# Two-layer network of gated feed-forward, mixer and hybrid attention blocks

A Trainium2 kernel in Tile, and a series of changes to it. Each change is traced through the code, then its result is given.

The residual stream stays on chip as eight tiles `self.x[k]` of 128 features by 512 tokens, and each weight or activation is split into a high and a low part that `acc` multiplies in three matmuls per item. The tensor engine accumulates into one-bank PSUM tiles, ScalarE makes copies, squares and table functions, VectorE does the arithmetic, and GpSimd adds squares. In `hybrid`, generators interleave projections with attention work, and `stick` advances a `fill` generator by the counts in `FS` and runs `hooks` that normalise groups and create the `zs` operands of the first three groups. Five output tiles are then formed at full width, the remaining three in two token halves by `project`, and `residual` scales them by an inverse root and adds them to `self.x`. Tile derives the waits from the tiles that instructions read and write, while `Order`, `issue_after` and `keep_in_program_order` fix some issue orders.

## The inputs

The reference program's inputs, by name, type and shape:

~~~text
x: float32 [1, 512, 1024]
norm_ffn1: float32 [2, 1024]
w_ffn1_in: float32 [2, 1024, 5632]
w_ffn1_out: float32 [2, 2816, 1024]
norm_mix: float32 [2, 1024]
w_in: float32 [2, 1024, 5640]
b_forget: float32 [2, 8]
ret_norm: float32 [2, 512]
w_o_ret: float32 [2, 512, 1024]
w_o_fox: float32 [2, 512, 1024]
w_out: float32 [2, 1024, 1024]
norm_ffn2: float32 [2, 1024]
w_ffn2_in: float32 [2, 1024, 5632]
w_ffn2_out: float32 [2, 2816, 1024]
norm_final: float32 [1024]
positions_2: int32 [1, 512]
norm_pre_2: float32 [2, 1024]
w_in_2: float32 [2, 1024, 3488]
attn_sinks_2: float32 [2, 4]
conv_w_2: float32 [2, 3, 256]
conv_b_2: float32 [2, 256]
mla_q_norm_2: float32 [2, 256]
mla_w_uq_2: float32 [2, 256, 384]
mla_kv_norm_2: float32 [2, 128]
mla_w_ukv_2: float32 [2, 128, 512]
group_norm_2: float32 [2, 1024]
w_out_2: float32 [2, 1024, 1024]
norm_post_2: float32 [2, 1024]
~~~

## The kernel

This version passes the check below. Parts that the changes do not touch are left out, as marked.

~~~python
from contextlib import ExitStack
from itertools import islice
import numpy as np
import concourse.bass as bass
import concourse.tile as tile
from concourse import mybir
from concourse._compat import with_exitstack
F32 = mybir.dt.float32
F32R = mybir.dt.float32r
I32 = mybir.dt.int32
AF = mybir.ActivationFunctionType
ALU = mybir.AluOpType
AX = mybir.AxisListType
PSUM = bass.MemoryType.PSUM
P = 128
S = 512
D = 1024
NK = 8
NF = 22
EPS = 1e-6
NEG = -1.0e30
SMALL = {}
def _small_layout():
    off = 0
    def add(name, n):
        nonlocal off
        SMALL[name] = (off, n)
        off += n
    for l in range(2):
        add(f"nf1{l}", 8)
        add(f"nmx{l}", 8)
        add(f"nf2{l}", 8)
        add(f"rn{l}", 4)
        add(f"bf{l}", 8)
    add("nfin", 8)
# ... lines 36 to 45 left out
N_SMALL = _small_layout()
CST = {"ident": (0, 128), "T": (128, 512), "caus": (640, 128), "swa": (768, 256),
       "sadd": (1024, 128), "tri": (1152, 128), "smul": (1280, 128), "negones": (1408, 128)}
N_CST = 1536
WC = 1056
HALVES = (slice(0, 256), slice(256, 512))
WB = 4
def weave(main, fill, ratio):
    acc = 0.0
    for _ in main:
        acc += ratio
        while acc >= 1.0:
            acc -= 1.0
            if next(fill, None) is None:
                acc = -1e9
    drain(fill)
def drain(gen):
    for _ in gen:
        pass
# ... lines 65 to 74 left out
def chain(*gens):
    for g in gens:
        yield from g
class Order:
    def __init__(self, tc, engine):
        self.tc, self.engine, self.last = tc, engine, None
    def __enter__(self):
        self.start = len(self.tc.nc.cur_bb.bb.instructions)
    def __exit__(self, *exc):
        for i in self.tc.nc.cur_bb.bb.instructions[self.start:]:
            if i.engine == self.engine:
                if self.last is not None:
                    self.tc.add_manual_dep(i, self.last.name, mybir.DependencyInfo(mybir.DependencyClass.NoSync, mybir.DependencyReason.DATA),
                                           reason="order")
                self.last = i
        return False
class Net:
    def __init__(self, ctx, tc, a):
        self.tc, self.nc, self.a = tc, tc.nc, a
        nc = self.nc
        en = ctx.enter_context
        self.cp = en(tc.tile_pool(name="const", bufs=1))
        self.xp = en(tc.tile_pool(name="xp", bufs=1))
        self.xgp = en(tc.tile_pool(name="xgp", bufs=16))
        self.wr = en(tc.tile_pool(name="wr", bufs=3))
        self.wh = en(tc.tile_pool(name="wh", bufs=WB))
        self.wl = en(tc.tile_pool(name="wl", bufs=WB))
        self.tp = en(tc.tile_pool(name="tp", bufs=6))
        self.rp = en(tc.tile_pool(name="rp", bufs=1))
        self.sp = en(tc.tile_pool(name="sp", bufs=2))
        self.ps = en(tc.tile_pool(name="ps", bufs=4, space=PSUM))
        cp = self.cp
        self.small = cp.tile([P, N_SMALL], F32, name="small")
        nc.scalar.dma_start(out=self.small, in_=a["small"])
        self.x = [self.xp.tile([P, S], F32, name=f"x{k}", tag=f"x{k}") for k in range(NK)]
        self.onesf = cp.tile([P, P], F32, name="onesf")
        nc.vector.memset(self.onesf, 1.0)
        self.one = self.onesf[:, 0:1]
    def constants(self):
        nc, cp, a = self.nc, self.cp, self.a
        self.identf = cp.tile([P, P], F32, name="identf")
        nc.sync.dma_start(out=self.identf, in_=a["cst"][:, 0:128])
        self.smul = cp.tile([P, P], F32, name="smul")
        o = CST["smul"][0]
        nc.sync.dma_start(out=self.smul, in_=a["cst"][:, o:o + 128])
        self.r = {}
        for nm in ("ident", "T", "caus", "swa", "sadd", "tri", "negones"):
# ... lines 122 to 124 left out
            t = cp.tile([P, n], F32R, name=f"r_{nm}")
            nc.scalar.copy(t, raw[:, :n])
            self.r[nm] = t
    def t(self, name="t"):
        return self.tp.tile([P, S], F32, tag="t", name=name)
    PS_BUFS = {"mm": 3, "s": 2, "tp": 2, "pv": 1}
    def pst(self, tag, name="ps"):
        return self.ps.tile([P, S], F32, tag=tag, bufs=self.PS_BUFS[tag], name=name)
    def mmps(self):
        return self.pst("mm", "mmps")
    def col(self, name, i):
        o, _ = SMALL[name]
        return self.small[:, o + i:o + i + 1]
    def cols(self, name):
        o, n = SMALL[name]
        return self.small[:, o:o + n]
    def weights(self, src, n=1024):
        nc = self.nc
        raw = self.wr.tile([P, WC], F32, tag="raw", name="wraw")
# ... lines 144 to 146 left out
        for i in range(2):
            r = raw[:, i * m:i * m + m]
            hi = self.wh.tile([P, WC // 2], F32R, tag="hi", name="whi")[:, :m]
            nc.scalar.copy(hi, r)
            lo = self.wl.tile([P, WC // 2], F32R, tag="lo", name="wlo")[:, :m]
            nc.vector.tensor_tensor(out=lo, in0=r, in1=hi.bitcast(F32), op=ALU.subtract)
            halves.append((hi, lo))
        def get(c, w):
            hi, lo = halves[c // m]
            c %= m
            return hi[:, c:c + w], lo[:, c:c + w]
        return get
    def acc(self, out, items, start=True, stop=True):
        mm = self.nc.tensor.matmul
        n = len(items)
        for i, (lh, ll, rh, rl) in enumerate(items):
            mm(out, lhsT=lh, rhs=rh, start=start and i == 0, stop=False)
            mm(out, lhsT=lh, rhs=rl, start=False, stop=False)
            mm(out, lhsT=ll, rhs=rh, start=False, stop=stop and i == n - 1)
    def split(self, hi, lo, src):
        self.nc.scalar.copy(hi, src)
        self.nc.vector.tensor_tensor(out=lo, in0=src, in1=hi.bitcast(F32), op=ALU.subtract)
    def split_scaled(self, hi, lo, src, scale):
        self.nc.scalar.activation(hi, src, AF.Copy, scale=scale)
        self.nc.vector.scalar_tensor_tensor(out=lo, in0=src, scalar=scale, in1=hi.bitcast(F32),
                                            op0=ALU.mult, op1=ALU.subtract)
    def rsqrt(self, out, ms, n, times=1.0):
        nc = self.nc
        y = self.sp.tile([P, 16], F32, tag="ny", name="ny")[:, :n]
        b = self.sp.tile([P, 16], F32, tag="nb", name="nb")[:, :n]
        nc.vector.tensor_scalar(out=y.bitcast(I32), in0=ms.bitcast(I32), scalar1=-0.5, scalar2=1597463007.0,
                                op0=ALU.mult, op1=ALU.add)
        nc.vector.tensor_tensor(out=b, in0=y, in1=y, op=ALU.mult)
        nc.vector.tensor_tensor(out=b, in0=b, in1=ms, op=ALU.mult)
        p = self.sp.tile([P, 16], F32, tag="np", name="np")[:, :n]
        nc.vector.tensor_scalar(out=p, in0=b, scalar1=0.375, scalar2=-1.25, op0=ALU.mult, op1=ALU.add)
        nc.vector.tensor_tensor(out=p, in0=p, in1=b, op=ALU.mult)
        nc.vector.scalar_tensor_tensor(out=y, in0=p, scalar=1.875, in1=y, op0=ALU.add, op1=ALU.mult)
        self.newton(out, y, ms, b, times)
    def newton(self, out, y, ms, b, times):
        nc = self.nc
        nc.vector.tensor_tensor(out=b, in0=y, in1=y, op=ALU.mult)
        nc.vector.scalar_tensor_tensor(out=b, in0=b, scalar=-0.5 * times, in1=ms, op0=ALU.mult, op1=ALU.mult)
        nc.vector.scalar_tensor_tensor(out=out, in0=b, scalar=1.5 * times, in1=y, op0=ALU.add, op1=ALU.mult)
    def colsum(self, out, *sqs):
        for i, sq in enumerate(sqs):
            n = sq.shape[-1] // 128
            for j in range(n):
                self.nc.tensor.matmul(out[:, j:j + 1], lhsT=sq[:, 128 * j:128 * j + 128], rhs=self.one,
                                      start=i == 0 and j == 0, stop=i == len(sqs) - 1 and j == n - 1)
    def bcast(self, out_ps, r):
        for j in range(r.shape[-1]):
            self.nc.tensor.transpose(out_ps[:, 128 * j:128 * j + 128], r[:, j:j + 1].to_broadcast([P, P]), self.identf)
    def smallcol(self, tag, n=4):
        return self.sp.tile([P, n], F32, tag=tag, name=tag)
    def norm_begin(self):
        self.xg = []
        self.sq = None
        self.sq2 = None
    def norm_half(self, k, gain, c):
        nc = self.nc
        if c.start == 0:
            self.xg.append(tuple(self.xgp.tile([P, S], F32R, tag="xg", name=n) for n in ("xh", "xl")))
        nc.scalar.activation(self.xg[k][0][:, c], self.x[k][:, c], AF.Copy, scale=gain)
        if k == 0:
            nc.scalar.activation(self.sq[:, c], self.x[k][:, c], AF.Square)
        else:
            q = self.t("sq")[:, c]
            nc.scalar.activation(q, self.x[k][:, c], AF.Square)
            nc.gpsimd.tensor_tensor(out=self.sq[:, c], in0=self.sq[:, c], in1=q, op=ALU.add)
    def norm_half_low(self, k, gain, c):
        hi, lo = self.xg[k]
        return self.nc.vector.scalar_tensor_tensor(out=lo[:, c], in0=self.x[k][:, c], scalar=gain, in1=hi[:, c].bitcast(F32),
                                                   op0=ALU.mult, op1=ALU.subtract)
    def norm_tile(self, k, gain, second=None):
        hi = self.xgp.tile([P, S], F32R, tag="xg", name="xh")
        lo = self.xgp.tile([P, S], F32R, tag="xg", name="xl")
        self.split_scaled(hi, lo, self.x[k], gain)
        self.xg.append((hi, lo))
        self.sq = self.add_square(self.sq, self.x[k])
        if second is not None:
            self.sq2 = self.add_square(self.sq2, self.x[k], scale=second)
    def add_square(self, acc, src, scale=1.0):
        nc = self.nc
        if acc is None:
            acc = self.t("sqa")
            nc.scalar.activation(acc, src, AF.Square, scale=scale)
            return acc
        q = self.t("sq")
        nc.scalar.activation(q, src, AF.Square, scale=scale)
        nc.gpsimd.tensor_tensor(out=acc, in0=acc, in1=q, op=ALU.add)
        return acc
    def rs_from(self, sq, width, tag, times=1.0, cs=None, table=None):
        nc = self.nc
        if cs is None:
            cs = self.pst("tp", "cs")
        sqs = sq if isinstance(sq, list) else [sq]
        n = sqs[0].shape[-1] // 128
        self.colsum(cs, *sqs)
        ms = self.smallcol("ms")[:, :n]
        nc.vector.tensor_scalar(out=ms, in0=cs[:, 0:n], scalar1=1.0 / width, scalar2=EPS, op0=ALU.mult, op1=ALU.add)
        r = self.smallcol(tag)[:, :n]
        if table is None:
            self.rsqrt(r, ms, n, times)
        else:
            y, b = self.smallcol("gy")[:, :n], self.smallcol("gb")[:, :n]
            table(nc.scalar.activation(y, ms, AF.Ln))
            table(nc.scalar.activation(y, y, AF.Exp, scale=-0.5))
            self.newton(r, y, ms, b, times)
        return r
    def bc_sbuf(self, r, tag="rsb", pool=None, tile_of=None, bank="pv"):
        b = self.pst(bank, "bc")
        self.bcast(b, r)
        t = tile_of() if tile_of else (pool or self.rp).tile([P, S], F32, tag=tag, name=tag)
        self.nc.scalar.copy(t, b)
        return t
    def norm_end(self):
        self.rs = self.rs_from(self.sq, D, "rs")
        self.rsb = self.bc_sbuf(self.rs)
    def items(self, w, xs, base=0):
        return [w(base + 128 * k, 128) + xs[k] for k in range(len(xs))]
    def proj(self, src, xs=None, w=None):
        w = w or self.weights(src)
        ps = self.mmps()
        self.acc(ps, self.items(w, xs or self.xg))
        return ps
    def ffn(self, w_in, w_out, next_gain, last=False, first=False):
        nc = self.nc
        with self.tc.tile_pool(name="ffn", bufs=1) as up:
# ... lines 276 to 286 left out
            for i in range(NF):
                pa = self.proj(w_in[2 * i], xg, w0 if i == 0 else None)
                pb = self.proj(w_in[2 * i + 1], xg)
                if i == 0:
                    if first:
# ... lines 292 to 297 left out
                t2 = self.t("t2")
                nc.vector.tensor_tensor(out=t2, in0=pb, in1=rsb, op=ALU.mult)
                nc.vector.tensor_tensor(out=t2, in0=t1, in1=t2, op=ALU.mult)
                hi = up.tile([P, S], F32R, tag="u", bufs=2 * NF, name="uh")
                lo = up.tile([P, S], F32R, tag="u", bufs=2 * NF, name="ul")
                self.split(hi, lo, t2)
                us.append((hi, lo))
            if last:
                self.norm2_begin()
            else:
                self.norm_begin()
            n = 0
            for m in range(8):
# ... lines 311 to 317 left out
                if last:
                    self.norm_tile(m, self.gfp[:, m:m + 1], self.col("nfin", m))
                else:
                    self.norm_tile(m, next_gain(m))
    def scale_rows(self, t, r, on_act):
        if on_act:
            self.nc.scalar.activation(t, t, AF.Copy, scale=r)
        else:
            self.nc.vector.tensor_scalar(out=t, in0=t, scalar1=r, scalar2=None, op0=ALU.mult)
    def softmax(self, ps, t, scale, bias=None):
        nc = self.nc
        mx = self.sp.tile([P, 1], F32, tag="mx", bufs=4, name="mx")
        if bias is not None:
            nc.vector.tensor_tensor_reduce(out=t, in0=ps, in1=bias, scale=1.0, scalar=-3.0e38, op0=ALU.add, op1=ALU.max, accum_out=mx)
            src = t
        else:
            nc.vector.tensor_reduce(out=mx, in_=ps, axis=AX.X, op=ALU.max)
            src = ps
        sm = self.sp.tile([P, 1], F32, tag="sm", bufs=4, name="sm")
        nc.vector.tensor_scalar(out=mx, in0=mx, scalar1=-scale, scalar2=None, op0=ALU.mult)
        nc.scalar.activation(t, src, AF.Exp, bias=mx, scale=scale, accum_out=sm)
        nc.vector.reciprocal(out=sm, in_=sm)
        self.scale_rows(t, sm, bias is None)
    def causal_pair(self, q_of, k_of, v_of, scale, bias, prob, ptile, evac):
        nc = self.nc
        mm = nc.tensor.matmul
        T = {}
        def place(e, i):
            key, o = ((("a", e), 0), (("m",), 256 * e), (("a", e), 128), (("b", e), 0))[i]
            if key not in T:
                T[key] = prob()
            return T[key][:, o:o + 128 * (i + 1)]
        def logits(i):
# ... lines 351 to 361 left out
            for e in range(2):
                self.softmax(sc[e], place(e, i), scale, None if bias is None else bias[e][:, :n])
        def bank(kb, half, pv):
            qs = [i for i in (2 * half, 2 * half + 1) if i >= kb]
# ... lines 366 to 386 left out
    def mix(self, l, next_gain):
# ... lines 388 to 390 left out
        C = {"rq": 0, "rk": 4, "rg": 8, "fq": 12, "fk": 16, "gr": 20, "gf": 28}
        with self.tc.tile_pool(name="mix", bufs=1) as mp:
            BUFS = {"A": 10, "c": 2, "v": 8, "qk": 10, "pt": 8, "raw": 8, "gt": 4}
            def mt(tag, dt=F32R, name=None):
                return mp.tile([P, S], dt, tag=tag, bufs=BUFS[tag], name=name or tag)
            def tok(src, n, banks, tts):
                ws = [self.weights(src[c][:, :4 * n], 4 * n) for c in range(2)]
                for tt in tts:
                    for k in range(NK):
                        sl = slice(128 * tt, 128 * tt + 128)
                        self.acc(banks[tt], [(xg[k][0][:, sl], xg[k][1][:, sl]) + ws[k // 4](n * (k % 4), n)],
                                 start=k == 0, stop=k == NK - 1)
            def v_evac(res, banks, half, rs):
                for tt in range(4):
                    c = slice(256 * half, 256 * half + 256)
                    self.split_scaled(res[tt][0][:, c], res[tt][1][:, c], banks[tt][:, 0:256], rs[:, tt:tt + 1])
            def pair_banks():
                b = [self.mmps(), self.mmps()]
                return [b[tt // 2][:, 256 * (tt % 2):256 * (tt % 2) + 256] for tt in range(4)]
# ... lines 410 to 415 left out
            z = self.sp.tile([P, 4, 8], F32, tag="ffz", name="ffz")
            e = self.sp.tile([P, 4, 8], F32, tag="ffe", name="ffe")
# ... lines 418 to 433 left out
            T = self.r["T"]
# ... lines 435 to 447 left out
            rcs = self.sp.tile([P, 16], F32, tag="rcs", name="rcs")
# ... lines 449 to 490 left out
            def ret_gate(h):
                ps = self.proj(w[C["rg"] + h], xg)
                g = self.t("g")
                nc.vector.tensor_tensor(out=g, in0=ps, in1=rsb, op=ALU.mult)
                th = self.t("th")
                nc.scalar.activation(th, g, AF.Tanh, scale=0.5)
                nc.vector.scalar_tensor_tensor(out=g, in0=th, scalar=1.0, in1=g, op0=ALU.add, op1=ALU.mult)
                nc.vector.scalar_tensor_tensor(out=raw[h], in0=raw[h], scalar=self.col(f"rn{l}", h), in1=g, op0=ALU.mult, op1=ALU.mult)
                yield 1
            def ret_norm():
                rr = self.smallcol("rr", 16)
                self.rsqrt(rr, rcs, 16)
                nc.vector.tensor_scalar(out=rr, in0=rr, scalar1=0.5, scalar2=None, op0=ALU.mult)
                for h in range(4):
                    b = self.pst("tp", "rbc")
                    self.bcast(b, rr[:, 4 * h:4 * h + 4])
                    nc.vector.tensor_tensor(out=raw[h], in0=raw[h], in1=b, op=ALU.mult)
                yield 1
            fv = []
            def fv_proj(half):
                if not fv:
                    fv.extend((mt("v"), mt("v")) for _ in range(4))
                fb = pair_banks()
                tok(a["mix_v"][l][2 + half], 256, fb, range(4))
                yield 1
                v_evac(fv, fb, half, rs)
                yield 1
# ... lines 518 to 542 left out
                def rows(e):
                    return slice(64 * e, 64 * e + 64)
                def evac(half, pv):
                    for e in range(2):
                        nc.scalar.copy(yt[p][rows(e), 256 * half:256 * half + 256], pv[rows(e), 256 * e:256 * e + 256])
# ... lines 548 to 553 left out
            def gate(nm, m, tile_of):
                ps = self.proj(w[C[nm] + m], xg)
                g = tile_of()
                nc.vector.tensor_tensor(out=g, in0=ps, in1=rsb, op=ALU.mult)
                nc.scalar.activation(g, g, AF.Tanh, scale=0.5)
                gates[nm, m] = g
                yield 1
# ... lines 561 to 617 left out
    def trig(self, cos, sin, ang):
        nc = self.nc
        nc.scalar.activation(cos, ang, AF.Abs)
        nc.vector.tensor_scalar(out=cos, in0=cos, scalar1=-1.0, scalar2=float(np.pi / 2), op0=ALU.mult, op1=ALU.add)
        nc.scalar.activation(cos, cos, AF.Sin)
        nc.scalar.activation(sin, ang, AF.Sin)
    def rope_tables(self, hp):
        nc, a = self.nc, self.a
        frq = hp.tile([P, 18], F32, name="frq")
# ... lines 627 to 629 left out
        self.cosq = hp.tile([P, S], F32, name="cosq")
        self.sinq = hp.tile([P, S], F32, name="sinq")
# ... lines 632 to 634 left out
        self.reduce_angle(ang, lambda dt, n: self.tp.tile([P, S], dt, tag="t", name=n))
        self.trig(self.cosq, self.sinq, ang)
        nc.vector.tensor_scalar(out=self.sinq, in0=self.sinq, scalar1=frq[:, 17:18], scalar2=None, op0=ALU.mult)
        pc = hp.tile([P, 4], I32, name="pc")
        nc.sync.dma_start(out=pc, in_=a["posc"])
        pf = hp.tile([P, 4], F32, name="pf")
        nc.vector.tensor_copy(pf, pc)
        self.cosk = hp.tile([P, 4, 16], F32, name="cosk")
        self.sink = hp.tile([P, 4, 16], F32, name="sink")
        nc.vector.tensor_tensor(out=self.sink, in0=pf.unsqueeze(2).to_broadcast([P, 4, 16]),
                                in1=frq[:, 0:16].unsqueeze(1).to_broadcast([P, 4, 16]), op=ALU.mult)
        self.reduce_angle(self.sink, lambda dt, n: self.tp.tile([P, S], dt, tag="t", name=n)[:, :64].rearrange("p (j c) -> p j c", j=4))
        self.trig(self.cosk, self.sink, self.sink)
    def hybrid(self, l, hp, rbp, out):
# ... lines 649 to 653 left out
        C = {"cq": 0, "ckv": 2, "aq": 3, "ak": 5, "dq": 6, "dk": 8, "bb": 10, "bc": 12, "bx": 14, "gate": 16}
        BUFS = {"qk": 13, "v": 10, "y": 8, "pt": 4, "pr": 8}
        def ht(tag, dt=F32R, name=None):
            return hp.tile([P, S], dt, tag=tag, bufs=BUFS[tag], name=name or tag)
# ... lines 658 to 674 left out
        if l == 0:
            rs0 = self.rs_from(self.sq, D, "rs0")
            cs = self.pst("tp", "cs1")
            self.colsum(cs, self.sq2)
            ms = self.smallcol("ms")
            nc.vector.tensor_tensor(out=ms, in0=rs0, in1=rs0, op=ALU.mult)
            nc.vector.scalar_tensor_tensor(out=ms, in0=cs[:, 0:4], scalar=1.0 / D, in1=ms, op0=ALU.mult, op1=ALU.mult)
            nc.vector.tensor_scalar(out=ms, in0=ms, scalar1=EPS, scalar2=None, op0=ALU.add)
            rs = self.smallcol("rs")
            self.rsqrt(rs, ms, 4)
            nc.vector.tensor_tensor(out=rs, in0=rs, in1=rs0, op=ALU.mult)
            rsb = self.bc_sbuf(rs)
        else:
            self.norm_end()
            rs, rsb = self.rs, self.rsb
# ... lines 690 to 722 left out
        self.colsum(cs[:, 4:8], sqkv)
        r2 = self.smallcol("r2")
        nc.vector.tensor_tensor(out=r2, in0=rs, in1=rs, op=ALU.mult)
        ms = self.smallcol("ms8", 8)
        for i, width in enumerate((256, 128)):
            nc.vector.scalar_tensor_tensor(out=ms[:, 4 * i:4 * i + 4], in0=cs[:, 4 * i:4 * i + 4], scalar=1.0 / width, in1=r2,
                                           op0=ALU.mult, op1=ALU.mult)
        nc.vector.tensor_scalar(out=ms, in0=ms, scalar1=EPS, scalar2=None, op0=ALU.add)
        rl = self.smallcol("rl", 8)
        self.rsqrt(rl, ms, 8)
        for i in range(2):
            nc.vector.tensor_tensor(out=rl[:, 4 * i:4 * i + 4], in0=rl[:, 4 * i:4 * i + 4], in1=rs, op=ALU.mult)
# ... lines 735 to 738 left out
        def gate(i):
            ps = self.proj(w[C["gate"] + i], xg)
            g = self.t("g")
            nc.vector.tensor_tensor(out=g, in0=ps, in1=rsb, op=ALU.mult)
            th = self.t("th")
            tanhs.append(nc.scalar.activation(th, g, AF.Tanh, scale=0.5))
            y[i] = ht("y", F32)
            nc.vector.scalar_tensor_tensor(out=y[i], in0=th, scalar=1.0, in1=g, op0=ALU.add, op1=ALU.mult)
            yield 1
        zs = {}
        def residual_norm():
            rs0b = self.bc_sbuf(rs0, "rsb2", rbp)
            yield 1
            for m in range(NK):
                self.tc.keep_in_program_order(nc.vector.scalar_tensor_tensor(
                    out=self.x[m], in0=self.x[m], scalar=self.col("nfin", m), in1=rs0b, op0=ALU.mult, op1=ALU.mult))
                yield 1
        def group(gi, ts, bank="tp"):
            sqs = []
            for t in ts:
                q = self.t("gsq")
                nc.scalar.activation(q, t, AF.Square)
                sqs.append(q)
            gated(gi, ts)
            b = self.pst(bank, "gbc")
            r = self.rs_from(sqs, 256, "gr", 0.5, b, table if gi else None)
            yield 1
            self.bcast(b, r)
            for i in (2 * gi, 2 * gi + 1):
                nc.vector.tensor_tensor(out=y[i], in0=y[i], in1=b, op=ALU.mult)
            yield 1
        def gated(gi, ts):
            for i, t in enumerate(ts):
                i += 2 * gi
                nc.vector.scalar_tensor_tensor(out=y[i], in0=t, scalar=self.col(f"ngrp{l}", i), in1=y[i], op0=ALU.mult, op1=ALU.mult)
        def operand(gi, tag):
            for i in (2 * gi, 2 * gi + 1):
                zs[i] = ht(tag, F32R, "zh"), ht(tag, F32R, "zl")
                self.split(*zs[i], y[i])
            yield 1
        def scaled(src, scale):
            ps = self.proj(src, xg)
            t = self.t("pq")
            if scale == 1.0:
                nc.vector.tensor_tensor(out=t, in0=ps, in1=rsb, op=ALU.mult)
            else:
                nc.vector.scalar_tensor_tensor(out=t, in0=ps, scalar=scale, in1=rsb, op0=ALU.mult, op1=ALU.mult)
            hi, lo = ht("qk"), ht("qk")
            self.split(hi, lo, t)
            return hi, lo
        aq = [scaled(w[C["aq"] + j], 1.0) for j in range(2)]
        akh, akl = scaled(w[C["ak"]], 1.0)
        sk = self.cols(f"snk{l}")
        sk8 = self.smallcol("sk8")
        nc.vector.tensor_scalar(out=sk8, in0=sk, scalar1=8.0, scalar2=None, op0=ALU.mult)
        def swa():
            ya = hp.tile([P, 2, S], F32, tag="dq0", bufs=1, name="ya")
            for i in range(4):
                n = 256 if i else 128
                qs = slice(128 * i, 128 * i + 128)
                ks = slice(128 * (i + 1) - n, 128 * (i + 1))
                prs = []
                for g in range(2):
# ... lines 802 to 809 left out
                    mx = self.sp.tile([P, 2], F32, tag="amx", bufs=4, name="amx")
                    sm = self.sp.tile([P, 2], F32, tag="asm", bufs=4, name="asm")
                    es = self.sp.tile([P, 2], F32, tag="aes", bufs=4, name="aes")
# ... lines 813 to 816 left out
                    for j in range(2):
                        nc.scalar.activation(pr[:, 256 * j:256 * j + n], sc[:, 256 * j:256 * j + n], AF.Exp, bias=mx[:, j:j + 1],
                                             scale=0.125, accum_out=sm[:, j:j + 1])
                    nc.vector.tensor_tensor(out=es, in0=mx, in1=sk[:, 2 * g:2 * g + 2], op=ALU.add)
                    nc.scalar.activation(es, es, AF.Exp)
                    nc.vector.tensor_tensor(out=sm, in0=sm, in1=es, op=ALU.add)
                    nc.vector.reciprocal(out=sm, in_=sm)
# ... lines 824 to 897 left out
            def rows(e):
                return slice(64 * e, 64 * e + 64)
            def evac(half, pv):
                for e in range(2):
                    nc.scalar.copy(yt[rows(e), 256 * half:256 * half + 256], pv[rows(e), 256 * e:256 * e + 256])
            def v_of(kb):
                c = 256 * (kb % 2) + 128 * p
                hi, lo = mla["v"][kb // 2]
                return hi[:, c:c + 128], lo[:, c:c + 128]
# ... lines 907 to 912 left out
        def stick_pad():
            for i in range(2):
                v = hp.tile([P, 2, S], F32R, tag=f"dq{i}", bufs=1, name="dq")
                for e in range(2):
                    nc.gpsimd.memset(v[64 - 64 * e:128 - 64 * e, e].bitcast(F32), 0.0)
                qpad.append(v)
# ... lines 919 to 928 left out
        def stick_key(p):
            def evac(ps):
                t = self.t("pq")
                nc.vector.tensor_tensor(out=t, in0=ps, in1=rsb, op=ALU.mult)
                dqk["k", p] = ht("qk"), ht("qk")
                self.split(*dqk["k", p], t)
            return steps(w[C["dk"] + p], evac)
        def stick_query(p):
            def evac(ps):
                t = dqk["q", p] = self.t("pq")
                nc.vector.scalar_tensor_tensor(out=t, in0=ps, scalar=0.125, in1=rsb, op0=ALU.mult, op1=ALU.mult)
            return steps(w[C["dq"] + p], evac)
        def stick_pads(p):
            for e in range(2):
                bs = slice(64 * e, 64 * e + 64)
                self.split(qpad[0][bs, e], qpad[1][bs, e], dqk["q", p][bs])
            yield 1
        yd = [None, None]
        nl, zs_, pvs, hl = {}, {}, {}, {}
        def both(t, w):
            return t.rearrange("p (e c) -> p e c", e=2)[:, :, 256 - w:]
        def width(half, kb):
            return 128 * (2 * half + 2 - max(2 * half, kb))
        def stick_logits(u):
# ... lines 953 to 963 left out
            t = hp.tile([P, S], F32, tag="lk", bufs=2, name="lk")
            t3 = both(t, w_)
            nc.scalar.activation(t3, z3, AF.Abs)
            table(nc.scalar.activation(t3, t3, AF.Exp, scale=-1.0))
            table(nc.scalar.activation(t3, t3, AF.Ln, bias=self.one))
            nc.vector.scalar_tensor_tensor(out=t3, in0=z3, scalar=0.0, in1=t3, op0=ALU.max, op1=ALU.add)
            nl[u] = ht("pr"), ht("pr")
            self.split(both(nl[u][0], w_), both(nl[u][1], w_), t3)
        def stick_probs(u):
# ... lines 973 to 985 left out
            t3 = both(t, w_)
            table(nc.scalar.activation(t3, z3, AF.Exp))
            hl[u] = both(ht("pt"), w_), both(ht("pt"), w_)
            self.split(*hl[u], t3)
        def stick_values(u):
            p, half, kb = u
            if yd[p] is None:
                yd[p] = ht("v", F32, "yd")
            c = 256 * (kb % 2) + 128 * p
# ... lines 995 to 1001 left out
            if kb == 2 * half:
                mm(p3[:, :, 0:128], lhsT=vh, rhs=h3[:, :, 0:128], start=False, stop=False)
                mm(p3[:, :, 128:], lhsT=vh, rhs=h3[:, :, 128:], start=False, stop=False)
            else:
                mm(p3, lhsT=vh, rhs=h3, start=top, stop=False)
            mm(p3, lhsT=vh, rhs=l3, start=False, stop=False)
# ... lines 1008 to 1012 left out
        def stick(fills, hooks):
# ... lines 1014 to 1016 left out
            for i in range(n + 2):
                for g in hooks.get(i, ()):
                    drain(g)
                for stage in range(3):
                    with order:
                        if stage == 0 and i < n:
                            stick_logits(units[i])
                        if stage == 2 and 2 <= i:
                            stick_values(units[i - 2])
                        if stage == 1 and 1 <= i <= n:
                            stick_probs(units[i - 1])
                    with order:
                        for _ in range(fills[i][stage]):
                            next(fill, None)
                        while stage == 0 and i == n // 2 - 1 and ("q", 1) not in dqk:
                            next(fill)
                    if stage == 0 and i == n // 2 - 1:
                        drain(stick_pads(1))
        H1, NFULL = 10, 5
        ZT = ['s', 's', 'tp'] + ['s', 'tp'] * 5
        NC, R1 = 2, 1.2
        FS = [(2, 2, 1)] * 5 + [(2, 2, 2)] * 4 + [(1, 1, 1)] * 3 + [(2, 2, 0)] * 2
        yb = []
        def conv(i):
            u, t = self.t("cu"), ht("v", F32, "yb")
            cw = [self.col(f"cw{l}", 2 * j + i) for j in range(3)]
            def one(ps):
                nc.vector.tensor_tensor(out=u, in0=ps, in1=rsb, op=ALU.mult)
                nc.vector.tensor_tensor(out=u, in0=u, in1=rsb, op=ALU.mult)
            def two(ps):
                nc.vector.tensor_tensor(out=u, in0=ps, in1=u, op=ALU.mult)
                nc.vector.tensor_scalar(out=t, in0=u, scalar1=cw[2], scalar2=None, op0=ALU.mult)
                nc.vector.scalar_tensor_tensor(out=t[:, 1:], in0=u[:, :511], scalar=cw[1], in1=t[:, 1:], op0=ALU.mult, op1=ALU.add)
                nc.vector.scalar_tensor_tensor(out=t[:, 2:], in0=u[:, :510], scalar=cw[0], in1=t[:, 2:], op0=ALU.mult, op1=ALU.add)
            def three(ps):
                nc.vector.tensor_tensor(out=u, in0=ps, in1=rsb, op=ALU.mult)
                nc.vector.scalar_tensor_tensor(out=t, in0=t, scalar=self.col(f"cb{l}", i), in1=u, op0=ALU.add, op1=ALU.mult)
                yb.append(t)
            return [steps(w[C[nm] + i], f) for nm, f in (("bc", one), ("bx", two), ("bb", three))]
        pre = []
        def set_table():
            with ExitStack() as st:
                for i in tanhs:
                    st.enter_context(self.tc.issue_after(i.ins))
                pre.append(nc.scalar.preload_act_table_set("natural_log_exp_and_others"))
            yield 1
        def table(i):
            self.tc.add_manual_dep(i.ins, pre[0].ins.name, mybir.DependencyInfo(mybir.DependencyClass.NoSync, mybir.DependencyReason.DATA),
                                   reason="table set")
        rn = residual_norm() if l == 0 else iter(())
        rn0 = [islice(rn, 1)] if l == 0 else []
        drain(chain(gate(0), gate(1)))
        weave(swa(), chain(mla_values(), mla_rope(), mla_query(0), mla_query(1), gate(4), gate(5), gate(6), gate(7), gate(2), gate(3), *rn0), 0.6)
        drain(set_table())
        stick_pad()
        weave(mla_attn(0), chain(stick_key(0), stick_query(0), stick_pads(0)), 2.0)
        c0 = conv(0)
        weave(mla_attn(1), ahead(c0[:NC]), R1)
        os_, outs, wts = {}, {}, {}
        early = (0, 1, 4, 5, 2, 3)
        def out_tile(m):
            os_[m] = ht("y", F32, "o")
# ... lines 1079 to 1090 left out
        def out_square(m, c):
            q = ht("v", F32, "sq")[:, c]
            nc.scalar.activation(q, os_[m][:, c], AF.Square)
            return q
        fill = ahead([*c0[NC:], stick_key(1), stick_query(1), *conv(1), out_early()])
        hooks = {}
        for i, g in ((2, group(2, yc, "mm")), (3, operand(0, "qk")), (4, operand(2, "qk")), (H1, group(1, yb, "mm")), (H1, operand(1, "v"))):
            hooks.setdefault(i, []).append(g)
        stick(FS, hooks)
        drain(fill)
        sqs = []
        for t in yd:
            q = self.t("gsq")
            nc.scalar.activation(q, t, AF.Square)
            sqs.append(q)
        gated(3, yd)
        drain(operand(3, "pr"))
        out2 = {}
        for m in range(2):
            out2[m] = self.pst("s", "wo2")
            self.acc(out2[m], [wts[m](128 * k, 128) + zs[k] for k in (6, 7)])
        bp = self.pst("pv", "gb")
        self.bcast(bp, self.rs_from(sqs, 256, "gr", 0.5, bp, table))
        b = ht("pt", F32, "gb")
        nc.scalar.copy(b, bp)
        for i in (6, 7):
            nc.vector.tensor_tensor(out=y[i], in0=y[i], in1=b, op=ALU.mult)
        drain(operand(3, "pr"))
        sq = None
        for m in range(NFULL):
            out_tile(m)
            if m < 2:
                nc.vector.tensor_tensor(out=os_[m], in0=out2[m], in1=b, op=ALU.mult)
                nc.vector.tensor_tensor(out=os_[m], in0=outs[m], in1=os_[m], op=ALU.add)
            else:
                wt = self.weights(a["hyb_out"][l][m])
                ps = self.pst("tp" if m < 4 else "mm", "wo")
                self.acc(ps, [wt(128 * k, 128) + zs[k] for k in early + (6, 7)])
                nc.scalar.copy(os_[m], ps)
                drain(islice(rn, 8 if m == NFULL - 1 else 2))
            q = out_square(m, slice(0, S))
            if sq is None:
                sq = q
            else:
                nc.gpsimd.tensor_tensor(out=sq, in0=sq, in1=q, op=ALU.add)
        for m in range(NFULL, 8):
            out_tile(m)
        if l == 0:
            self.norm_begin()
            self.sq = ht("v", F32, "sqh")
        pin = self.tc.keep_in_program_order
        wts = {}
        def project(c, sqs, order):
            sqs.append(sq[:, c])
            for n, m in enumerate(order):
                if c.start == 0 or m < 6:
                    wts[m] = self.weights(a["hyb_out"][l][m])
                ps = self.mmps()[:, 0:256]
                self.acc(ps, [wts[m](128 * k, 128) + tuple(v[:, c] for v in zs[k]) for k in range(8)])
                nc.scalar.copy(os_[m][:, c], ps)
                q = out_square(m, c)
                if n < len(order) - 2:
                    nc.gpsimd.tensor_tensor(out=sqs[0], in0=sqs[0], in1=q, op=ALU.add)
                else:
                    sqs.append(q)
                yield 1
        def residual(c, sqs):
            pb = self.pst("pv", "pb")[:, 0:256]
            self.bcast(pb, self.rs_from(sqs, D, "rsp", table=table))
            yield 1
            for n in range(NK + 2):
                if n < NK:
                    o = os_[n][:, c]
                    pin(nc.vector.scalar_tensor_tensor(out=o, in0=o, scalar=self.col(f"npost{l}", n), in1=pb, op0=ALU.mult, op1=ALU.mult))
                if 1 <= n <= NK:
                    k = n - 1
                    x = self.x[k][:, c]
                    pin(nc.vector.tensor_tensor(out=x, in0=x, in1=os_[k][:, c], op=ALU.add))
                    if l == 0:
                        self.norm_half(k, self.col("npre1", k), c)
                    else:
                        nc.sync.dma_start(out=out[k][:, c], in_=x)
                if l == 0 and n >= 2:
                    k = n - 2
                    pin(self.norm_half_low(k, self.col("npre1", k), c))
                yield 1
        first_sqs, second_sqs = [], []
        drain(project(HALVES[0], first_sqs, list(range(NFULL, 8))))
        drain(project(HALVES[1], second_sqs, [6, 7] + list(range(NFULL, 6))))
        drain(residual(HALVES[0], first_sqs))
        drain(residual(HALVES[1], second_sqs))
    def norm2_begin(self):
        nc = self.nc
        self.norm_begin()
        self.gfp = self.cp.tile([P, 8], F32, name="gfp")
        nc.vector.tensor_tensor(out=self.gfp, in0=self.cols("nfin"), in1=self.cols("npre0"), op=ALU.mult)
@with_exitstack
def tile_kernel(ctx: ExitStack, tc: tile.TileContext, a: dict, out: bass.AP):
# ... lines 1189 to 1193 left out
    with tc.tile_pool(name="hyb", bufs=1) as hp, tc.tile_pool(name="rbp", bufs=2) as rbp:
# ... lines 1195 to 1197 left out
def _pack(w):
    *b, k, m = w.shape
    w = w.reshape(*b, k // P, P, m // P, P)
    n = len(b)
    return np.ascontiguousarray(w.transpose(*range(n), n + 2, n + 1, n, n + 3)).reshape(*b, m // P, P, k)
def _pack_ffn_in(w):
    p = _pack(w)
    f = p.shape[1] // 2
    return np.ascontiguousarray(np.stack([p[:, :f], p[:, f:]], axis=2)).reshape(p.shape)
def _pack_ffn_out(w):
    p = _pack(w).reshape(2, 8, P, NF, P).transpose(0, 1, 3, 2, 4).reshape(2, NF, 8, P, P)
    return np.ascontiguousarray(p.transpose(0, 1, 3, 2, 4)).reshape(2, NF, P, 1024)
def _rope_table():
    half = 64
    inv = np.power(10000.0, -np.arange(0, 128, 2).astype(np.float64) / 128).astype(np.float32)
    ang = (np.arange(S, dtype=np.float32)[None, :] * inv[:, None]).astype(np.float64)
    c, s = np.cos(ang), np.sin(ang)
    return np.stack([np.concatenate([c, c]), np.concatenate([-s, s])]).astype(np.float32)
def _decay_table():
    lg = np.log1p(-np.exp2(-5.0 - np.arange(4.0)))
    d = np.arange(S)[None, :] - np.arange(P)[:, None]
    return np.stack([np.where(d >= 0, np.exp(g * np.maximum(d, 0)), 0.0) * 128.0 ** -0.5 for g in lg]).astype(np.float32)
# ... lines 1220 to 1222 left out
    def put(name, v):
        o, n = CST[name]
        c[:, o:o + n] = v
# ... lines 1226 to 1236 left out
def _layout(inp):
# ... lines 1238 to 1245 left out
    o = np.cumsum([0, 512, 512, 512, 512, 512, 512, 512, 8, 1024, 1024])
    part = {n: w[:, :, o[i]:o[i + 1]] for i, n in enumerate(("rq", "rk", "rv", "rg", "fq", "fk", "fv", "ff", "gr", "gf"))}
    a["mix_w"] = np.concatenate([_pack(part[n]) for n in ("rq", "rk", "rg", "fq", "fk", "gr", "gf")], axis=1)
    mv = np.zeros((2, 4, 2, P, WC), np.float32)
    ffk = part["ff"].reshape(2, 2, 4, P, 8).transpose(0, 1, 3, 2, 4)
    for i, n in enumerate(("rv", "fv")):
        v = part[n].reshape(2, 2, 4, P, 2, 256).transpose(0, 4, 1, 3, 2, 5)
        for h in range(2):
            if i == 0 and h == 0:
                mv[:, 0] = np.concatenate([v[:, 0], ffk], -1).reshape(2, 2, P, WC)
            else:
                mv[:, 2 * i + h, :, :, :1024] = v[:, h].reshape(2, 2, P, 1024)
    a["mix_v"] = mv
# ... lines 1259 to 1263 left out
    def put(name, v):
        o, n = SMALL[name]
        sm[:, o:o + n] = v
    def colsof(v):
        return v.reshape(-1, P).T
    for l in range(2):
        put(f"nf1{l}", colsof(f["norm_ffn1"][l]))
        put(f"nmx{l}", colsof(f["norm_mix"][l]))
        put(f"nf2{l}", colsof(f["norm_ffn2"][l]))
        put(f"rn{l}", colsof(f["ret_norm"][l]))
        put(f"bf{l}", f["b_forget"][l][None, :])
    put("nfin", colsof(f["norm_final"]))
# ... lines 1276 to 1307 left out
    frq[:, 16] = np.tile(fr, 8)
    frq[:, 17] = np.tile(np.repeat([-1.0, 1.0], 16), 4)
# ... lines 1310 to 1313 left out
_OUT = ((NK, P, S), "float32")
def kernel(**inputs):
# ... lines 1316 to 1319 left out
    for name, v in _layout(inputs).items():
        v = np.ascontiguousarray(v)
        arrays[f"in_{name}_dram"] = v
        aps[name] = nc.dram_tensor(f"in_{name}_dram", v.shape, mybir.dt.from_np(v.dtype), kind="ExternalInput").ap()
    out = nc.dram_tensor("out_0_dram", _OUT[0], mybir.dt.from_np(np.dtype(_OUT[1])), kind="ExternalOutput").ap()
# ... lines 1325 to 1330 left out
~~~

## The check

Each version is built for the chip and then run in the instruction-level simulator with its race detector on. The run must end, and the outputs must be finite and agree with the reference within bounds. A version can fail by a data race (a PSUM bank conflict among them), a semaphore race, a deadlock, NaN or inf, wrong values, a read of memory that it has not written, or a refusal by the build. The simulator fills memory that was never written with NaN and refuses most reads of bytes that still belong to an earlier tile. Tile gives a tile its slot at its first write; tiles of one tag take their slots in the order in which the code first writes them, while other ready work may be reordered; a deadlock over slots is found when the kernel is built.

## Change 1, to the kernel above

~~~diff
--- before.py
+++ after.py
@@ -1117,7 +1117,7 @@
             nc.vector.tensor_tensor(out=y[i], in0=y[i], in1=b, op=ALU.mult)
         drain(operand(3, "pr"))
         sq = None
-        for m in range(NFULL):
+        for m in range(6):
             out_tile(m)
             if m < 2:
                 nc.vector.tensor_tensor(out=os_[m], in0=out2[m], in1=b, op=ALU.mult)
@@ -1127,7 +1127,7 @@
                 ps = self.pst("tp" if m < 4 else "mm", "wo")
                 self.acc(ps, [wt(128 * k, 128) + zs[k] for k in early + (6, 7)])
                 nc.scalar.copy(os_[m], ps)
-                drain(islice(rn, 8 if m == NFULL - 1 else 2))
+                drain(islice(rn, 2))
             q = out_square(m, slice(0, S))
             if sq is None:
                 sq = q
~~~

The change runs the full-width output loop over `range(6)` instead of `range(NFULL)` and advances `rn` by two steps in every pass that drains it. Two things are to be checked: whether `rn` has rescaled all eight `self.x` tiles before `residual` adds to them, and whether each output tile's square enters the sums passed to `rs_from` exactly once across this loop and `project`.

In layer 0 `residual_norm` yields once after building `rs0b`, then once after each of `NK` = 8 products into `self.x[m]`. `rn0 = [islice(rn, 1)]` takes the first yield. Passes 0 and 1 use `out2` and drain nothing. Passes 2, 3, 4 and 5 drain two steps each, which is 4 × 2 = 8 tiles. Every `self.x` tile is rescaled before `residual` runs, so this place holds.

`NFULL` is still 5. The loop now forms tiles 0 to 5 and adds their squares over `slice(0, S)` into `sq`. Then `for m in range(NFULL, 8)` calls `out_tile(5)` again, and `project` starts from `sqs.append(sq[:, c])`. The first half's order 5, 6, 7 adds the square of tile 5 into `sqs[0]`; the second half's order 6, 7, 5 appends it as the last entry.

`colsum` sums every entry, so each token's `ms` holds nine squares where `D` = 1024 covers eight tiles. With tiles of equal energy, `pb` shrinks by √(8/9) ≈ 0.943. The branch added to every `self.x` tile is about six percent too small, in both layers.

Verdict: it gives wrong values.

Result: the version gave wrong values.

~~~text
output 0 (1, 512, 1024): relative error 7.331e-02 (under 2e-2 is asked for); farthest at (0, 137, 374): 0.8169416785240173 for -0.5297834873199463
~~~

## Change 2, to the kernel above

This one passes the check and is taken as given; later changes start from it.

~~~diff
--- before.py
+++ after.py
@@ -1034,8 +1034,8 @@
                         drain(stick_pads(1))
         H1, NFULL = 10, 5
         ZT = ['s', 's', 'tp'] + ['s', 'tp'] * 5
-        NC, R1 = 2, 1.2
-        FS = [(2, 2, 1)] * 5 + [(2, 2, 2)] * 4 + [(1, 1, 1)] * 3 + [(2, 2, 0)] * 2
+        NC, R1 = 2, 1.6
+        FS = [(2, 2, 1)] * 5 + [(2, 2, 2)] * 4 + [(2, 1, 1)] * 3 + [(2, 2, 0)] * 2
         yb = []
         def conv(i):
             u, t = self.t("cu"), ht("v", F32, "yb")
~~~

## Change 3, on top of change 2

~~~diff
--- before.py
+++ after.py
@@ -1127,7 +1127,7 @@
                 ps = self.pst("tp" if m < 4 else "mm", "wo")
                 self.acc(ps, [wt(128 * k, 128) + zs[k] for k in early + (6, 7)])
                 nc.scalar.copy(os_[m], ps)
-                drain(islice(rn, 8 if m == NFULL - 1 else 2))
+                drain(islice(rn, 2))
             q = out_square(m, slice(0, S))
             if sq is None:
                 sq = q
@@ -1156,7 +1156,7 @@
                 yield 1
         def residual(c, sqs):
             pb = self.pst("pv", "pb")[:, 0:256]
-            self.bcast(pb, self.rs_from(sqs, D, "rsp", table=table))
+            self.bcast(pb, self.rs_from(sqs, D, "rsp"))
             yield 1
             for n in range(NK + 2):
                 if n < NK:
~~~

The change advances `rn` by two steps in every draining pass of the output loop and drops `table` from the `rs_from` call in `residual`. Two things are to be checked: whether `rsqrt` gives `residual` an inverse root accurate enough over both halves, and whether `rn` has rescaled all eight `self.x` tiles before `residual` adds `os_` to them.

Each half is 256 tokens, so `rs_from` has `n` = 256 // 128 = 2 columns. `rsqrt` seeds `y` from the bits of `ms` with constant 1597463007, within 3.5 percent. The factor 1.875 − 1.25`b` + 0.375`b`² leaves about 2.5 · 0.035³ ≈ 1.1e-4, and `newton` squares that to about 2e-8. With `times` 1.0 this is the inverse root to fp32 accuracy in both halves, so that place holds.

`residual_norm` has nine yields: one after `rs0b`, then one after each of eight products into `self.x[m]`. `rn0` takes the first. With `NFULL` = 5, only `m` = 2, 3 and 4 reach `drain(islice(rn, 2))`, which gives 3 × 2 = 6 products, `self.x[0]` to `self.x[5]`. The generator stands suspended after the sixth.

`residual` then adds `os_[6]` and `os_[7]` to tiles still lacking the factor `nfin` times `rs0b`. `norm_half` squares those tiles into the next norm, and layer 1 has `rn = iter(())`, so they stay unscaled. Features 768 to 1023 keep the wrong magnitude in the output, and the disturbed norm reaches every other feature.

Verdict: it gives wrong values.

Result: the version gave wrong values.

~~~text
output 0 (1, 512, 1024): relative error 1.086e+00 (under 2e-2 is asked for); farthest at (0, 134, 788): 16.847774505615234 for 2.569889545440674
~~~

## Change 4, on top of change 2

~~~diff
--- before.py
+++ after.py
@@ -1110,7 +1110,7 @@
             out2[m] = self.pst("s", "wo2")
             self.acc(out2[m], [wts[m](128 * k, 128) + zs[k] for k in (6, 7)])
         bp = self.pst("pv", "gb")
-        self.bcast(bp, self.rs_from(sqs, 256, "gr", 0.5, bp, table))
+        self.bcast(bp, self.rs_from(sqs, 256, "gr", 0.5, bp))
         b = ht("pt", F32, "gb")
         nc.scalar.copy(b, bp)
         for i in (6, 7):
~~~

The change drops `table` from the last group's `rs_from` call, so its inverse root comes from `rsqrt` rather than the `Ln` and `Exp` activations. Two things are to be checked: whether `rsqrt` with `times` 0.5 yields the same scaled inverse root as the former path, and whether `ms` is computed from the column sums in `bp` before `bcast` overwrites them.

Both arms of `rs_from` finish in `newton` with `times` = 0.5: `b` becomes −0.25·`y`²·`ms`, and `out` is (`b` + 0.75)·`y`, half of a Newton step. Only the starting `y` differs. `rsqrt` takes it from the bits of `ms`. The Trainium skill's "VectorE: DVE Perf Modes" says integer operands are converted to fp32, exact below 2^24; that rounding is some 1e-5 of `y`, against a seed error up to 3.5 percent. The quadratic in `b` cuts this to about 2.5 · 0.035³ ≈ 1.1e-4, and `newton` to about 2e-8. Four columns fit the 16-wide `ny`, `nb` and `np` tiles. The scaled root agrees to fp32 accuracy.

`sqs` holds two 512-token tiles, so `colsum` issues 2 × 4 matmuls into `bp[:, 0:4]`. `ms` reads those columns on VectorE, `r` is computed from `ms`, and each transpose in `bcast` reads `r`. The overwrite of `bp` therefore depends on the read through data, and Tile also tracks the write after the read. `ms` has the sums before the bank changes.

Verdict: it passes the check.

Result: the version passed the check.
